# A change to a kernel

A Trainium2 kernel in Tile. Each change is traced through the code before it is run; then its result is given, and at the end why.

## The inputs

From the reference program:

~~~python
D_MODEL = 1024
BATCH = 1
SEQ = 256
DEPTH = 2
N_MIXERS = 2
GRID_W = 64
Q_BLOCK = 128
EPS = 1e-6
A_HEAD_DIM = 64
A_N_HEADS = D_MODEL // (2 * A_HEAD_DIM)
A_ROT = A_HEAD_DIM // 4
ROPE_THETA_1D = 500000.0
B_HEAD_DIM = 128
B_N_HEADS = D_MODEL // B_HEAD_DIM
B_N_KV = max(1, B_N_HEADS // 4)
B_GROUP = B_N_HEADS // B_N_KV
ROPE_THETA_AXIAL = 10000.0
D_FF = -(-8 * D_MODEL // (3 * 256)) * 256
N_A_LAYERS = (DEPTH + 1) // 2
N_B_LAYERS = DEPTH // 2
DEPTH_2 = 1
GMLP_WIDTH = 768
GMLP_GROUPS = 4
GMLP_GROUP_DIM = GMLP_WIDTH // GMLP_GROUPS
GMLP_CHUNK = 128
HEAD_DIM = 64
HEADS_PER_GROUP = 4
DILATED_GROUPS = ((128, 1), (512, 4), (2048, 16))
N_ATTN_GROUPS = 3
N_ATTN_HEADS = N_ATTN_GROUPS * HEADS_PER_GROUP
ATTN_WIDTH = N_ATTN_HEADS * HEAD_DIM
ATTN_OUT_WIDTH = HEADS_PER_GROUP * HEAD_DIM
ATTN_BLOCK = 128
ROPE_THETA = 500000.0
ROT_DIM = HEAD_DIM // 4
N_BRANCHES = 2
IN_WIDTH = 2 * GMLP_WIDTH + 3 * ATTN_WIDTH + N_BRANCHES * D_MODEL
D_FF_2 = 2816
def setup_inputs(seed=0):
    out = dict(first_inputs(seed))
    for name, value in second_inputs(seed + 1).items():
        if name != "x":
            out[name + "_2"] = value
    return out
def setup_inputs(seed=0):
    import zlib
    import numpy as np
    out = dict(_drawn_inputs(seed))
    spreads = {}
    factors = {'ada_b': 2.785,
     'norm1_g': 8.0,
     'norm2_g': 5.829,
     'a_lam_q1': 3.585,
     'a_lam_k1': 8.0,
     'a_lam_q2': 8.0,
     'a_subln_g': 8.0,
     'b_qnorm_g': 8.0,
     'b_knorm_g': 8.0,
     'mix_norm_g_2': 4.736,
     'gmlp_norm_g_2': 8.0,
     'ffn_norm_g_2': 10.926,
     'conv_b_2': 31.464,
     'final_norm_g_2': 8.064}
    for name, (base, spread) in spreads.items():
        noise = np.random.default_rng([zlib.crc32(name.encode()), seed]).standard_normal(out[name].shape)
        drawn = base * np.exp(spread * noise) if base else spread * noise
        out[name] = __import__('jax').numpy.asarray(drawn.astype(out[name].dtype))
    for name, factor in factors.items():
        out[name] = (out[name] * factor).astype(out[name].dtype)
    return out
~~~

## The kernel

This version passes the check below. Parts that the changes do not touch are left out, as marked.

~~~python
import math
from contextlib import ExitStack
import numpy as np
import concourse.bass as bass
import concourse.tile as tile
from concourse import mybir
from concourse._compat import with_exitstack
F32 = mybir.dt.float32
F32R = mybir.dt.float32r
I32 = mybir.dt.int32
AF = mybir.ActivationFunctionType
ALU = mybir.AluOpType
AX = mybir.AxisListType
PSUM = bass.MemoryType.PSUM
S = 256
UN = 1024
RB = 10
LIFT = 0
TM = 2
D = 1024
KC = 8
FC = 22
EPS = 1e-6
PI_LO = float(np.nextafter(np.float32(math.pi), np.float32(0)))
NEG = -1e30
COLS = {}
_n = 0
for _name, _w in (
    ("adab0", 48), ("adab1", 48), ("n1g0", 8), ("n1g1", 8), ("n2g0", 8), ("n2g1", 8),
    ("fing", 8), ("mixg", 8), ("ffng", 8), ("fin2g", 8), ("subg", 1), ("bs", 4),
    ("cw0", 22), ("cw1", 22), ("cw2", 22), ("cb", 22),
):
    COLS[_name] = (_n, _w)
    _n += _w
NCOL = _n
ROWS = {}
_n = 0
for _name, _w in (("lam", 256), ("qng", 128), ("kng", 128)):
    ROWS[_name] = (_n, _w)
    _n += _w
NROW = _n
CONS = {}
# ... lines 43 to 46 left out
NCON = _n
class Stream:
    def __init__(self, nc, units, raw_p, hi_p, lo_p, rb, ahead):
        self.nc, self.units = nc, units
        self.raw_p, self.hi_p, self.lo_p = raw_p, hi_p, lo_p
        self.rb, self.ahead = rb, ahead
        self.ndma = 0
        self.nconv = 0
        self.raw, self.hi, self.lo = {}, {}, {}
        self.cur = -1
    def dma(self, upto):
        while self.ndma <= min(upto, len(self.units) - 1):
            j = self.ndma
            ap = self.units[j]
            n = ap.shape[1]
            t = self.raw_p.tile([128, UN], F32, tag="raw", name="raw")
            self.last_dma = self.nc.sync.dma_start(out=t[:, :n], in_=ap)
            self.raw[j] = t
            self.ndma += 1
    def conv(self, upto, prefetch=True):
        while self.nconv <= min(upto, len(self.units) - 1):
# ... lines 68 to 70 left out
            hi = self.hi[j] = self.hi_p.tile([128, UN], F32R, tag="hi", name="hi")
            lo = self.lo[j] = self.lo_p.tile([128, UN], F32R, tag="lo", name="lo")
            raw = self.raw.pop(j)
            self.nc.scalar.copy(hi[:, :n], raw[:, :n])
            self.last_lo = self.nc.vector.tensor_tensor(lo[:, :n], raw[:, :n], hi[:, :n].bitcast(F32), op=ALU.subtract)
            self.nconv += 1
            if prefetch:
                self.dma(j + self.rb)
    def next_raw(self):
        self.cur += 1
        self.nconv += 1
        return self.raw.pop(self.cur)
    def next(self, prefetch=True):
        self.cur += 1
        self.conv(self.cur + (self.ahead if prefetch else 0), prefetch)
        return self.hi.pop(self.cur), self.lo.pop(self.cur)
class Lane:
    def __init__(self, tc, width, lift=0):
        self.tc, self.width, self.lift = tc, width, lift
        self.wait, self.act, self.done = [], [], set()
    def step(self, gen):
        with self.tc.high_priority(offset=min(self.lift, self.tc.cur_priority)) if self.lift else ExitStack():
            next(gen)
    def add(self, gen, deps=(), front=False):
        key = object()
        self.wait.insert(0 if front else len(self.wait), (key, gen, deps))
        return key
    def tick(self):
        for item in list(self.act):
            try:
                self.step(item[1])
            except StopIteration:
                self.act.remove(item)
                self.done.add(item[0])
        if len(self.act) < self.width:
            for item in self.wait:
                if all(d in self.done for d in item[2]):
                    self.wait.remove(item)
                    try:
                        self.step(item[1])
                        self.act.append(item[:2])
                    except StopIteration:
                        self.done.add(item[0])
                    break
    def busy(self):
        return bool(self.wait or self.act)
    def finish(self, keys):
        while not all(k in self.done for k in keys):
            self.tick()
@with_exitstack
def fused_blocks_kernel(ctx, tc, A, out):
    nc = tc.nc
    V, SC, T, G = nc.vector, nc.scalar, nc.tensor, nc.gpsimd
    uid = iter(range(1000))
    def pool(name, bufs=1, **kw):
        return ctx.enter_context(tc.tile_pool(name=name, bufs=bufs, **kw))
    cst = pool("cst")
    per = pool("per")
    raw_p = pool("rawp", RB)
    hi_p = pool("hip", 4)
    lo_p = pool("lop", 4)
    nrm = pool("nrm", 1)
    sq_p = pool("sqp", 3)
    mm_p = pool("mmp", 4, space=PSUM)
    at_p = pool("atp", 4, space=PSUM)
    class Phase:
        def __init__(self):
            self.st = ExitStack()
            self.pools = {}
        def __enter__(self):
            return self
        def __exit__(self, *a):
            return self.st.__exit__(*a)
        def tile(self, shape, dt, tag, bufs=1):
            if tag not in self.pools:
                self.pools[tag] = self.st.enter_context(tc.tile_pool(name=f"ph_{tag}_{next(uid)}", bufs=bufs))
            return self.pools[tag].tile(shape, dt, tag=tag, name=tag)
    def mmb():
        return mm_p.tile([128, 512], F32, tag="mm", name="mm")
    def atb():
        return at_p.tile([128, 512], F32, tag="at", name="at")
    def f32(ap):
        return ap.bitcast(F32)
    units = []
    def add_units(name, part=None):
        ap = A[name]
        for i in part or range(ap.shape[0]):
            if ap.shape[2] <= UN:
                units.append(ap[i])
                continue
            o = 0
            for k in (8, 7, 7):
                units.append(ap[i, :, o:o + k * 128])
                o += k * 128
    add_units("qkv0a")
    add_units("qkv0b")
    add_units("wo0")
    add_units("fin0")
    add_units("fout0")
    add_units("qkv1")
    add_units("wo1")
# ... lines 172 to 182 left out
    W = Stream(nc, units, raw_p, hi_p, lo_p, RB, 3)
    cb = cst.tile([128, D], F32, name="cb")
    nc.sync.dma_start(out=cb, in_=A["c"].broadcast_to([128, D]))
    cols = cst.tile([128, NCOL], F32, name="cols")
    SC.dma_start(out=cols, in_=A["cols"])
    x = per.tile([128, KC, S], F32, name="x")
    for i in range(0, KC, 4):
        nc.sync.dma_start(out=x[:, i:i + 4], in_=A["x"][:, i:i + 4])
    pos = cst.tile([128, 2], I32, name="pos")
    cons = cst.tile([128, NCON], F32, name="cons")
    rows = cst.tile([128, NROW], F32, name="rows")
    def late_inputs():
        nc.sync.dma_start(out=cons, in_=A["cons"])
        nc.sync.dma_start(out=rows, in_=A["rows"].broadcast_to([128, NROW]))
        nc.sync.dma_start(out=pos, in_=A["pos"])
    def col(name, i=0, n=None):
        o, w = COLS[name]
        return cols[:, o + i:o + (w if n is None else i + n)]
    def row(name):
        o, w = ROWS[name]
        return rows[:, o:o + w]
    def con(name):
        o, w = CONS[name]
        return cons[:, o:o + w]
    ident = con("ident")
    onesD = cst.tile([128, 128], F32, name="onesD")
    V.memset(onesD, 1.0 / D)
    ones128 = cst.tile([128, 128], F32, name="ones128")
    V.memset(ones128, 1.0 / 128)
    epsc = cst.tile([128, 1], F32, name="epsc")
    V.memset(epsc, EPS)
    hepsc = cst.tile([128, 1], F32, name="hepsc")
    V.memset(hepsc, -0.5 * EPS)
    mod = [cst.tile([128, 48], F32, name=f"mod{i}") for i in range(2)]
    ada_raw = {}
    early = ctx.enter_context(ExitStack())
    ada_p = early.enter_context(tc.tile_pool(name="adap", bufs=4))
    def ada_dma(l, u):
        t = ada_p.tile([128, D], F32, tag="ada", name="ada")
        with tc.issue_after(W.last_dma.ins) if W.ndma else ExitStack():
            nc.sync.dma_start(out=t, in_=A[f"ada{l}"][u])
        ada_raw[l, u] = t
    def ada_dot(l, u):
        w = ada_raw.pop((l, u))
        with tc.issue_after(W.last_lo.ins) if hasattr(W, "last_lo") else ExitStack():
            V.tensor_tensor_reduce(
                out=w, in0=w, in1=cb, scale=1.0, scalar=0.0, op0=ALU.mult, op1=ALU.add,
                accum_out=mod[l][:, u:u + 1],
            )
    adab = [col("adab0"), col("adab1")]
    modv = [cst.tile([128, 48], F32, name=f"modv{i}") for i in range(2)]
    def pair(t, base):
        return t[:, base:base + 16].rearrange("p (k two) -> p k two", two=2)
    def mod_shift_scale(l, base, g, k0, n):
        m, b, v = pair(mod[l], base), pair(adab[l], base), pair(modv[l], base)
        ks = slice(k0, k0 + n)
        V.tensor_tensor(v[:, ks, :], m[:, ks, :], b[:, ks, :], op=ALU.add)
        V.scalar_tensor_tensor(v[:, ks, 1], v[:, ks, 1], 1.0, g[:, ks], op0=ALU.add, op1=ALU.mult)
    def mod_gate(l, base, n=8):
        V.tensor_tensor(modv[l][:, base:base + n], mod[l][:, base:base + n], adab[l][:, base:base + n], op=ALU.add)
    def scale_col(l, base, k):
        return modv[l][:, base + 2 * k + 1:base + 2 * k + 2]
    def shift_col(l, base, k):
        return modv[l][:, base + 2 * k:base + 2 * k + 1]
    def gate_col(l, base, c):
        return modv[l][:, base + c:base + c + 1]
    tab = {"load": None, "used": []}
    def table(name):
        with ExitStack() as st:
            for i in tab["used"]:
                st.enter_context(tc.issue_after(i))
            tab["load"] = SC.preload_act_table_set(name).ins
        tab["used"] = [tab["load"]]
    def lut(*a, **k):
        with tc.issue_after(tab["load"]):
            i = SC.activation(*a, **k)
        tab["used"].append(i.ins)
        return i
    LNEXP, SILU, GELU, EXPTANH = "natural_log_exp_and_others", "silu_and_others", "gelu_and_others", "exp_and_others"
    def mm3(o, sh, sl, mh, ml, start, stop):
        T.matmul(o, lhsT=sh, rhs=mh, start=start, stop=False)
        T.matmul(o, lhsT=sh, rhs=ml, start=False, stop=False)
        T.matmul(o, lhsT=sl, rhs=mh, start=False, stop=stop)
    def rsqrt_refine(y, neg_half_a, tmp, out_y):
        V.tensor_tensor(tmp, y, y, op=ALU.mult)
        V.tensor_tensor(tmp, tmp, neg_half_a, op=ALU.mult)
        V.scalar_tensor_tensor(out_y, tmp, 1.5, y, op0=ALU.add, op1=ALU.mult)
    hh = per.tile([128, KC, S], F32R, name="hh")
    hl = per.tile([128, KC, S], F32R, name="hl")
    xa = per.tile([128, KC, S], F32, name="xa")
    nst = {}
    def norm_chunk(c, sq_scale_col=None):
        xc = x[:, c, :]
        if c == 0:
            nst["acc"] = nrm.tile([128, S], F32, tag="acc", name="acc")
            SC.activation(nst["acc"], xc, AF.Square)
        else:
            sq = sq_p.tile([128, S], F32, tag="sq", name="sq")
            SC.activation(sq, xc, AF.Square)
            if c < KC - 1:
                V.tensor_tensor(nst["acc"], nst["acc"], sq, op=ALU.add)
            else:
                nst["sq"] = sq
    def rstd_from(ss):
        y = nrm.tile([128, S], F32, tag="rs_y", name="rs_y")
        a = nrm.tile([128, S], F32, tag="rs_a", name="rs_a")
        tmp = nrm.tile([128, S], F32, tag="rs_t", name="rs_t")
        o = nrm.tile([128, S], F32, tag="rs_o", name="rs_o")
        lut(y, ss, AF.Ln, bias=epsc)
        lut(y, y, AF.Exp, scale=-0.5)
        V.tensor_scalar(a, ss, -0.5, -0.5 * EPS, op0=ALU.mult, op1=ALU.add)
        rsqrt_refine(y, a, tmp, o)
        return o
    def sum_sq():
        ss = atb()[:, :S]
        T.matmul(ss, lhsT=onesD, rhs=nst["acc"], start=True, stop=False)
        T.matmul(ss, lhsT=onesD, rhs=nst["sq"], start=False, stop=True)
        return ss
    def split_h(c, shift):
        t = xa[:, c, :]
        if shift is None:
            SC.copy(hh[:, c, :], t)
            V.tensor_tensor(hl[:, c, :], t, f32(hh[:, c, :]), op=ALU.subtract)
        else:
            SC.activation(hh[:, c, :], t, AF.Identity, bias=shift)
            V.scalar_tensor_tensor(
                hl[:, c, :], t, shift, f32(hh[:, c, :]), op0=ALU.add, op1=ALU.subtract
            )
    def update_x(c, ps, gate, a_col):
        if gate is None:
            V.tensor_tensor(x[:, c, :], ps, x[:, c, :], op=ALU.add)
        else:
            V.scalar_tensor_tensor(x[:, c, :], ps, gate, x[:, c, :], op0=ALU.mult, op1=ALU.add)
        norm_chunk(c)
        if a_col is not None:
            SC.activation(xa[:, c, :], x[:, c, :], AF.Copy, scale=a_col)
    def finish_norm(shift):
        r = rstd_from(sum_sq())
        for c in range(KC):
            V.tensor_tensor(xa[:, c, :], xa[:, c, :], r, op=ALU.mult)
            split_h(c, None if shift is None else shift(c))
    att = Lane(tc, 4, LIFT)
    ada = Lane(tc, 1)
    rate = [1.0, 0.0]
    def tick():
        att.tick()
        rate[1] += rate[0]
        while rate[1] >= 1.0:
            rate[1] -= 1.0
            ada.tick()
    need = {}
    def ada_job(l, us, after):
        def g():
            for i, u in enumerate(us):
                for v in us[i:i + 4]:
                    if (l, v) not in ada_raw:
                        ada_dma(l, v)
                ada_dot(l, u)
                yield
            after()
        return g()
    def evac_rope(ph, bank, cc, ss_):
        tm = ph.tile([128, 2, 4, 64], F32, "tm", TM)
        b = bank.rearrange("p (t n e) -> p t n e", t=2, n=4)
        SC.copy(tm[:, :, :, 16:], b[:, :, :, 16:])
        ra = ph.tile([128, 2, 4, 16], F32, "ra")
        rb = ph.tile([128, 2, 4, 16], F32, "rb")
# ... lines 350 to 360 left out
    def split_bank(bank, n, hi, lo):
        SC.copy(hi, bank[:, :n])
        V.tensor_tensor(lo, bank[:, :n], f32(hi), op=ALU.subtract)
    def trans2(ph, tm, tag, bufs=2):
        bk = atb()
        for j in range(2):
            for t in range(2):
                T.transpose(bk[:, j * 256 + t * 128:j * 256 + t * 128 + 128], tm[:, t, j * 128:(j + 1) * 128], ident)
        hi = ph.tile([128, 512], F32R, tag + "h", bufs)
        lo = ph.tile([128, 512], F32R, tag + "l", bufs)
        split_bank(bk, 512, hi, lo)
        return hi.rearrange("p (j q) -> p j q", j=2), lo.rearrange("p (j q) -> p j q", j=2)
    def trans2f(ph, tm, tag, bufs=2):
        bk = atb()
        for j in range(2):
            for t in range(2):
                T.transpose(bk[:, j * 256 + t * 128:j * 256 + t * 128 + 128], tm[:, t, j * 128:(j + 1) * 128], ident)
        o = ph.tile([128, 2, 256], F32, tag, bufs)
        SC.copy(o.rearrange("p j q -> p (j q)"), bk)
        return o
    def trans_wf(ph, p):
        bk = atb()
        for kt in range(2):
            for qt in range(2):
                T.transpose(bk[:, kt * 256 + qt * 128:kt * 256 + qt * 128 + 128], p[:, qt, kt * 128:kt * 128 + 128], ident)
        o = ph.tile([128, 2, 256], F32, "wT", 2)
        SC.copy(o.rearrange("p j q -> p (j q)"), bk)
        return o
    ropea_c = con("ropea")[:, 0:32].rearrange("p (t e) -> p t e", t=2)
    ropea_s = con("ropea")[:, 32:64].rearrange("p (t e) -> p t e", t=2)
    def proj_tok(bank):
        for u in range(2):
            wh, wl = W.next()
            w_h = wh.rearrange("p (k n) -> p k n", k=4)
            w_l = wl.rearrange("p (k n) -> p k n", k=4)
            for t in range(2):
                ts_ = slice(t * 128, t * 128 + 128)
                for k in range(4):
                    kk = 4 * u + k
                    mm3(bank[:, t * 256:t * 256 + 256], hh[:, kk, ts_], hl[:, kk, ts_], w_h[:, k], w_l[:, k],
                        kk == 0 and t == 0, kk == KC - 1 and t == 1)
            tick()
    def proj_feat(o, wh, wl, k0, kn, mh, ml, first, last):
        for k in range(kn):
            ks = slice(k * 128, k * 128 + 128)
            mm3(o, wh[:, ks], wl[:, ks], mh[:, k0 + k], ml[:, k0 + k], first and k == 0, last and k == kn - 1)
    def trans_w(ph, ws):
        bk = atb()
        for kt in range(2):
            for qt in range(2):
                T.transpose(bk[:, kt * 256 + qt * 128:kt * 256 + qt * 128 + 128], ws[qt][:, kt * 128:kt * 128 + 128], ident)
        hi = ph.tile([128, 512], F32R, "wTh", 2)
        lo = ph.tile([128, 512], F32R, "wTl", 2)
        split_bank(bk, 512, hi, lo)
        return hi.rearrange("p (j q) -> p j q", j=2), lo.rearrange("p (j q) -> p j q", j=2)
    def avmm(o, wT, vs, es):
        (wh_, wl_), (vh, vl) = wT, vs
        for kt in range(2):
            T.matmul(o, lhsT=vh[:, kt, es], rhs=wh_[:, kt], start=kt == 0, stop=False)
            T.matmul(o, lhsT=vh[:, kt, es], rhs=wl_[:, kt], start=False, stop=False)
            T.matmul(o, lhsT=vl[:, kt, es], rhs=wh_[:, kt], start=False, stop=kt == 1)
    def out_proj(oh, ol, hk, preps, l, gbase, abase):
        acc = None
        held = []
        for h in range(8):
            if acc is None:
                att.finish(preps)
                acc = [mmb() for _ in range(4)]
            att.finish([hk[h]])
            wh, wl = W.next()
            if h < 6:
                for c in range(KC):
                    cs = slice(c * 128, c * 128 + 128)
                    mm3(acc[c // 2][:, (c % 2) * 256:(c % 2) * 256 + 256], wh[:, cs], wl[:, cs], oh[:, h], ol[:, h], h == 0 and c % 2 == 0, False)
                tick()
            else:
                held.append((wh, wl))
        ada.finish([need[f"g1{l}"], need[f"s2{l}"]])
        rate[0] = 0.72
        for b in range(4):
            for c in (2 * b, 2 * b + 1):
                cs = slice(c * 128, c * 128 + 128)
                for j in range(2):
                    wh, wl = held[j]
                    mm3(acc[b][:, (c % 2) * 256:(c % 2) * 256 + 256], wh[:, cs], wl[:, cs], oh[:, 6 + j], ol[:, 6 + j], False, j == 1 and c % 2 == 1)
            for c in (2 * b, 2 * b + 1):
                update_x(c, acc[b][:, (c % 2) * 256:(c % 2) * 256 + 256], gate_col(l, gbase, c), scale_col(l, abase, c))
        tick()
    def ffn_in():
        b = mmb()
        for u in range(2):
            wh, wl = W.next()
            w_h = wh.rearrange("p (k s n) -> p k s n", k=4, s=2)
            w_l = wl.rearrange("p (k s n) -> p k s n", k=4, s=2)
            for k in range(4):
                kk = 4 * u + k
                for s in range(2):
                    mm3(b[:, s * 256:s * 256 + 256], w_h[:, k, s], w_l[:, k, s], hh[:, kk], hl[:, kk], kk == 0 and s == 0, kk == KC - 1 and s == 1)
            if u == 0:
                tick()
        return b
    def ffn_out(ffh, ffl, upd):
        for c in range(KC):
            b = atb()[:, :S]
            f = 0
            for n in (8, 7, 7):
                wh, wl = W.next()
                proj_feat(b, wh, wl, f, n, ffh, ffl, f == 0, f + n == FC)
                f += n
                if f < FC:
                    tick()
            upd(c, b)
            tick()
    def swiglu(upd, needs):
        table(SILU)
        with Phase() as ph:
            ffh = ph.tile([128, FC, S], F32R, "ffh")
            ffl = ph.tile([128, FC, S], F32R, "ffl")
            for f in range(FC):
                b = ffn_in()
                sg = ph.tile([128, S], F32, "sg", 2)
                pr = ph.tile([128, S], F32, "pr", 2)
                lut(sg, b[:, :S], AF.Silu)
                V.tensor_tensor(pr, b[:, S:], sg, op=ALU.mult)
                SC.copy(ffh[:, f], pr)
                V.tensor_tensor(ffl[:, f], pr, f32(ffh[:, f]), op=ALU.subtract)
                tick()
            ada.finish([need[n] for n in needs])
            table(LNEXP)
            ffn_out(ffh, ffl, upd)
    cc2 = cst.tile([128, 2, 16], F32, name="cc2")
    ss2 = cst.tile([128, 2, 16], F32, name="ss2")
    def rope_tables():
        rp = cst.tile([128, 2, 16], F32, name="rp")
        rn = cst.tile([128, 2, 16], F32, name="rn")
        rh = cst.tile([128, 2, 16], F32R, name="rh")
        rl = cst.tile([128, 2, 16], F32, name="rl")
        rm = cst.tile([128, 2, 16], F32, name="rm")
        posf = cst.tile([128, 2], F32, name="posf")
# ... lines 500 to 513 left out
        for _ in range(2):
# ... lines 515 to 519 left out
            for pc in pieces:
                for r_ in (f32(rh), rl):
                    V.tensor_scalar(rm, r_, -pc, None, op0=ALU.mult)
                    V.tensor_tensor(rp, rp, rm, op=ALU.add)
                yield
        V.tensor_scalar(rp, rp, PI_LO, -PI_LO, op0=ALU.min, op1=ALU.max)
        V.tensor_scalar(rm, rp, -1.0, None, op0=ALU.mult)
        V.tensor_tensor(rm, rm, rp, op=ALU.max)
# ... lines 528 to 531 left out
    table(SILU)
    lut(cb, cb, AF.Silu)
    table(LNEXP)
    def start_dma(k):
        if k < KC:
            ada_dma(0, 2 * k)
            ada_dma(0, 2 * k + 1)
            W.dma(2 * k + 1)
    start_dma(0)
    start_dma(1)
    ss0 = atb()[:, :S]
    for k in range(KC):
        SC.activation(xa[:, k, :], x[:, k, :], AF.Square)
        T.matmul(ss0, lhsT=onesD, rhs=xa[:, k, :], start=k == 0, stop=k == KC - 1)
    r0 = rstd_from(ss0)
    for k in range(KC):
        V.tensor_tensor(xa[:, k, :], x[:, k, :], r0, op=ALU.mult)
    def layer0():
        ph = Phase()
        banks = [mmb() for _ in range(4)] + [atb() for _ in range(4)]
        for k in range(KC):
            ada_dot(0, 2 * k)
            ada_dot(0, 2 * k + 1)
            start_dma(k + 2)
            if k == 3:
                late_inputs()
            mod_shift_scale(0, 0, col("n1g0"), k, 1)
            sc, sh = scale_col(0, 0, k), shift_col(0, 0, k)
            V.tensor_scalar(xa[:, k, :], xa[:, k, :], sc, sh, op0=ALU.mult, op1=ALU.add)
            SC.copy(hh[:, k, :], xa[:, k, :])
            V.tensor_tensor(hl[:, k, :], xa[:, k, :], f32(hh[:, k, :]), op=ALU.subtract)
            for g in range(2):
                w = W.next_raw()
                for t in range(2):
                    ts_ = slice(t * 128, t * 128 + 128)
                    for j in range(4):
                        T.matmul(banks[4 * g + j][:, t * 256:t * 256 + 256], lhsT=xa[:, k, ts_],
                                 rhs=w[:, j * 256:j * 256 + 256], start=k == 0 and t == 0, stop=k == KC - 1 and t == 1)
        for u in range(16, 16 + RB):
            W.dma(u)
            if u % 2 == 0 and (u - 16) // 2 < 3:
                ada_dma(0, u // 2 + 8)
        lamt = cst.tile([128, 8], F32, name="lamt")
        lj = cst.tile([128, 64], F32, name="lj")
# ... lines 576 to 582 left out
        gsub = cst.tile([128, 1], F32, name="gsub")
        V.tensor_scalar(gsub, col("subg"), 1.0 - LAM0, None, op0=ALU.mult)
        lut(lamt[:, 2:4], lamt[:, 0:2], AF.Exp)
        V.tensor_tensor(lamt[:, 4:5], lamt[:, 3:4], lamt[:, 2:3], op=ALU.subtract)
        V.tensor_scalar(lamt[:, 5:6], lamt[:, 4:5], -LAM0, None, op0=ALU.add)
        neglam = lamt[:, 5:6]
        oh = ph.tile([128, 8, S], F32R, "oh")
        ol = ph.tile([128, 8, S], F32R, "ol")
        grp = {}
        vts = {}
        def prep_a(g, q, k):
            qt = evac_rope(ph, q, ropea_c, ropea_s)
            kt = evac_rope(ph, k, ropea_c, ropea_s)
            yield
            grp[g] = trans2f(ph, qt, "qT", 4), trans2f(ph, kt, "kT", 4)
        def prep_v(g, v):
            vts[g] = ph.tile([128, 2, 256], F32, "vt", 4)
            SC.copy(vts[g].rearrange("p t e -> p (t e)"), v)
        def head_a(h):
            g, j = divmod(h, 2)
            qT, kT = grp[g]
            bks = [atb(), atb()]
            for qt in range(2):
                qs = slice(qt * 128, qt * 128 + 128)
                for c in range(2):
                    rs_ = slice(64 * c, 64 * c + 64)
                    T.matmul(bks[c][:, qt * 256:qt * 256 + 256], lhsT=qT[rs_, j, qs], rhs=kT[rs_, j], start=qt == 0, stop=qt == 1)
            st = ph.tile([128, 24], F32, "st", 4)
            p = ph.tile([128, 4, 256], F32, "p", 3)
            for c in range(2):
                V.tensor_reduce(st[:, 2 * c:2 * c + 2], bks[c].rearrange("p (q k) -> p q k", q=2), axis=AX.X, op=ALU.max)
            V.tensor_scalar(st[:, 4:8], st[:, 0:4], -0.125, None, op0=ALU.mult)
            for c in range(2):
                for qt in range(2):
                    i = 2 * c + qt
                    lut(p[:, i], bks[c][:, qt * 256:qt * 256 + 256], AF.Exp, bias=st[:, 4 + i:5 + i], scale=0.125,
                        accum_out=st[:, 8 + i:9 + i])
            V.reciprocal(st[:, 12:16], st[:, 8:12])
            V.tensor_scalar(st[:, 14:16], st[:, 14:16], neglam, None, op0=ALU.mult)
            for qt in range(2):
                SC.activation(p[:, 2 + qt], p[:, 2 + qt], AF.Copy, scale=st[:, 14 + qt:15 + qt])
                V.scalar_tensor_tensor(p[:, qt], p[:, qt], st[:, 12 + qt:13 + qt], p[:, 2 + qt], op0=ALU.mult, op1=ALU.add)
            yield
            wT = trans_wf(ph, p)
            yield
            while g not in vts:
                yield
            vt = vts[g]
            av = atb()[:, :256].rearrange("p (t e) -> p t e", t=2)
            for qt in range(2):
                for kt in range(2):
                    T.matmul(av[:, qt], lhsT=wT[:, kt, qt * 128:qt * 128 + 128], rhs=vt[:, kt, j * 128:j * 128 + 128],
                             start=qt == 0 and kt == 0, stop=qt == 1 and kt == 1)
            ao = ph.tile([128, 2, 128], F32, "ao", 2)
            for qt in range(2):
                SC.activation(ao[:, qt], av[:, qt], AF.Square, accum_out=st[:, 16 + qt:17 + qt])
            V.tensor_scalar(st[:, 16:18], st[:, 16:18], 1.0 / 128, EPS, op0=ALU.mult, op1=ALU.add)
            lut(st[:, 18:20], st[:, 16:18], AF.Ln)
            lut(st[:, 18:20], st[:, 18:20], AF.Exp, scale=-0.5)
            V.tensor_scalar(st[:, 16:18], st[:, 16:18], -0.5, None, op0=ALU.mult)
            rsqrt_refine(st[:, 18:20], st[:, 16:18], st[:, 20:22], st[:, 22:24])
            for qt in range(2):
                SC.activation(ao[:, qt], av[:, qt], AF.Copy, scale=st[:, 22 + qt:23 + qt])
            yield
            bk = atb()[:, :S]
            for qt in range(2):
                T.transpose(bk[:, qt * 128:qt * 128 + 128], ao[:, qt], ident)
            SC.activation(oh[:, h, :], bk, AF.Copy, scale=gsub)
            V.scalar_tensor_tensor(ol[:, h, :], bk, gsub, f32(oh[:, h, :]), op0=ALU.mult, op1=ALU.subtract)
        gk = {}
        hk = {}
        last = ()
        for g in range(4):
            for _ in prep_a(g, banks[g], banks[4 + g]):
                pass
        for h in range(8):
            hk[h] = att.add(head_a(h))
        att.tick()
        need["g10"] = ada.add(ada_job(0, list(range(16, 24)), lambda: mod_gate(0, 16)))
        need["s20"] = ada.add(ada_job(0, list(range(24, 40)), lambda: mod_shift_scale(0, 24, col("n2g0"), 0, 8)))
        need["g20"] = ada.add(ada_job(0, list(range(40, 48)), lambda: mod_gate(0, 40)))
        need["s11"] = ada.add(ada_job(1, list(range(0, 16)), lambda: mod_shift_scale(1, 0, col("n1g1"), 0, 8)))
        need["g11"] = ada.add(ada_job(1, list(range(16, 24)), lambda: mod_gate(1, 16)))
        need["s21"] = ada.add(ada_job(1, list(range(24, 40)), lambda: mod_shift_scale(1, 24, col("n2g1"), 0, 8)))
        need["g21"] = ada.add(ada_job(1, list(range(40, 48)), lambda: mod_gate(1, 40)))
        rate[0] = 1.2
        for g in range(4):
            b = mmb()
            proj_tok(b)
            prep_v(g, b)
        with ph:
            out_proj(oh, ol, hk, [], 0, 16, 24)
    layer0()
    finish_norm(lambda c: shift_col(0, 24, c))
    swiglu(lambda c, b: update_x(c, b, gate_col(0, 40, c), scale_col(1, 0, c)), ("g20", "s11"))
    finish_norm(lambda c: shift_col(1, 0, c))
    rb_c = con("ropeb")[:, 0:256].rearrange("p (t r e) -> p t r e", t=2, r=2)
    rb_s = con("ropeb")[:, 256:512].rearrange("p (t r e) -> p t r e", t=2, r=2)
    def layer1(ph):
        def norm_rope(bank, g):
            b = bank.rearrange("p (t n e) -> p t n e", t=2, n=2)
            tm = ph.tile([128, 2, 2, 128], F32, "tm", 2)
            st = ph.tile([128, 16], F32, "st2", 3)
            sqj = ph.tile([128, 128], F32, "sqj")
            for t in range(2):
                for n in range(2):
                    i = 2 * t + n
                    SC.activation(sqj, b[:, t, n], AF.Square, accum_out=st[:, i:i + 1])
            V.tensor_scalar(st[:, 4:8], st[:, 0:4], 1.0 / 128, EPS, op0=ALU.mult, op1=ALU.add)
            lut(st[:, 8:12], st[:, 4:8], AF.Ln)
            lut(st[:, 8:12], st[:, 8:12], AF.Exp, scale=-0.5)
            V.tensor_scalar(st[:, 4:8], st[:, 4:8], -0.5, None, op0=ALU.mult)
# ... lines 695 to 699 left out
            ra = ph.tile([128, 2, 2, 64], F32, "ra")
            rb = ph.tile([128, 2, 2, 64], F32, "rb")
# ... lines 702 to 713 left out
        def prep_k(bank):
            kt = norm_rope(bank, row("kng"))
            yield
            kv["k"] = trans2(ph, kt, "k1", 1)
        def prep_v(bank):
            vh = ph.tile([128, 2, 256], F32R, "v1h")
            vl = ph.tile([128, 2, 256], F32R, "v1l")
            split_bank(bank, 512, vh.rearrange("p t e -> p (t e)"), vl.rearrange("p t e -> p (t e)"))
            kv["v"] = vh, vl
            yield
        def prep_q(g, bank):
            qt = norm_rope(bank, row("qng"))
            yield
            grp[g] = trans2(ph, qt, "qT", 4)
        BS = 128 ** -0.5
        oh1 = ph.tile([128, 8, S], F32R, "oh")
        ol1 = ph.tile([128, 8, S], F32R, "ol")
        def head_b(h):
            g, j = divmod(h, 2)
            qh, ql = grp[g]
            kh, kl = kv["k"]
            vh, vl = kv["v"]
            n = h // 4
            bk = atb()
            p = ph.tile([128, 2, 256], F32, "p", 3)
            st = ph.tile([128, 8], F32, "st", 4)
            for qt in range(2):
                qs = slice(qt * 128, qt * 128 + 128)
                mm3(bk[:, qt * 256:qt * 256 + 256], qh[:, j, qs], ql[:, j, qs], kh[:, n], kl[:, n], True, True)
            V.tensor_reduce(st[:, 0:2], bk.rearrange("p (c k) -> p c k", c=2), axis=AX.X, op=ALU.max)
            V.tensor_scalar(st[:, 2:4], st[:, 0:2], -BS, None, op0=ALU.mult)
            for qt in range(2):
                lut(
                    p[:, qt], bk[:, qt * 256:qt * 256 + 256], AF.Exp, bias=st[:, 2 + qt:3 + qt], scale=BS,
                    accum_out=st[:, 4 + qt:5 + qt],
                )
            V.reciprocal(st[:, 6:8], st[:, 4:6])
            for qt in range(2):
                V.tensor_scalar(p[:, qt], p[:, qt], st[:, 6 + qt:7 + qt], None, op0=ALU.mult)
            yield
            wT = trans_w(ph, [p[:, 0], p[:, 1]])
            yield
            av = atb()[:, :S]
            avmm(av, wT, (vh, vl), slice(n * 128, n * 128 + 128))
            SC.copy(oh1[:, h, :], av)
            V.tensor_tensor(ol1[:, h, :], av, f32(oh1[:, h, :]), op=ALU.subtract)
        hk = {}
        qk_ = []
        b = mmb()
        proj_tok(b)
        kk = [att.add(prep_k(b))]
        b = mmb()
        proj_tok(b)
        kk.append(att.add(prep_v(b)))
        for g in range(4):
            b = mmb()
            proj_tok(b)
            q = att.add(prep_q(g, b), front=True)
            qk_.append(q)
            for j in range(2):
                hk[2 * g + j] = att.add(head_b(2 * g + j), (q, *kk))
        out_proj(oh1, ol1, hk, qk_, 1, 16, 24)
    with Phase() as ph1:
# ... lines 777 to 779 left out
    gfm = cst.tile([128, 8], F32, name="gfm")
    V.tensor_tensor(gfm, col("fing"), col("mixg"), op=ALU.mult)
    def upd_final(c, b):
# ... lines 783 to 787 left out
        if c == 0:
            nst["acc2"] = nrm.tile([128, S], F32, tag="acc2", name="acc2")
            SC.activation(nst["acc2"], xc, AF.Square)
        else:
            sq = sq_p.tile([128, S], F32, tag="sq", name="sq")
            SC.activation(sq, xc, AF.Square)
            if c < KC - 1:
                V.tensor_tensor(nst["acc2"], nst["acc2"], sq, op=ALU.add)
            else:
                nst["sq2"] = sq
    swiglu(upd_final, ("g21",))
    while ada.busy():
        ada.tick()
    early.close()
    s1 = sum_sq()
    s2 = atb()[:, :S]
    T.matmul(s2, lhsT=onesD, rhs=nst["acc2"], start=True, stop=False)
    T.matmul(s2, lhsT=onesD, rhs=nst["sq2"], start=False, stop=True)
    r1 = rstd_from(s1)
    r1s = nrm.tile([128, S], F32, tag="r1s", name="r1s")
    V.tensor_copy(r1s, r1)
    m2 = nrm.tile([128, S], F32, tag="m2", name="m2")
# ... lines 810 to 819 left out
    yah = ph2.tile([128, 6, S], F32R, "yah")
    yal = ph2.tile([128, 6, S], F32R, "yal")
    v2h = ph2.tile([128, 2, 768], F32R, "v2h")
    v2l = ph2.tile([128, 2, 768], F32R, "v2l")
    ybh = ph2.tile([128, 2, S], F32R, "ybh")
    ybl = ph2.tile([128, 2, S], F32R, "ybl")
    with Phase() as ph:
        wsm = ph.tile([128, 4, 128], F32, "wsm")
        wsh = ph.tile([128, 4, 128], F32R, "wsh")
        wsl = ph.tile([128, 4, 128], F32R, "wsl")
        gmg = ph.tile([128, 768], F32, "gmg")
# ... lines 831 to 837 left out
        vz = ph.tile([128, 2, 768], F32, "vz")
        uz = ph.tile([128, 2, 768], F32, "uz")
        vnh = ph.tile([128, 2, 768], F32R, "vnh")
        vnl = ph.tile([128, 2, 768], F32R, "vnl")
        table(GELU)
        for i in range(6):
            b = mmb()
            proj_tok(b)
            dst = (vz if i < 3 else uz)[:, :, (i % 3) * 256:(i % 3) * 256 + 256]
            lut(dst, b.rearrange("p (t n) -> p t n", t=2), AF.Gelu)
        def spatial():
            st = ph.tile([128, 16], F32, "st2")
            sj = ph.tile([128, 768], F32, "sj")
# ... lines 851 to 859 left out
            for t in range(2):
                V.scalar_tensor_tensor(vz[:, t], vz[:, t], st[:, 8 + t:9 + t], gmg, op0=ALU.mult, op1=ALU.mult)
                SC.copy(vnh[:, t], vz[:, t])
                V.tensor_tensor(vnl[:, t], vz[:, t], f32(vnh[:, t]), op=ALU.subtract)
                yield
            for g in range(4):
                bk = atb()
                o = bk[:, :384].rearrange("p (t n) -> p t n", t=2)
                gs = slice(g * 192, g * 192 + 192)
                mm3(o, wsh[:, g], wsl[:, g], vnh[:, :, gs], vnl[:, :, gs], True, True)
                V.scalar_tensor_tensor(uz[:, :, gs], o, col("bs", g, 1), uz[:, :, gs], op0=ALU.add, op1=ALU.mult)
                if g % 2:
                    yield
            for j in range(3):
                bk = atb()
                for i in range(2):
                    for t in range(2):
# ... lines 877 to 880 left out
                if j < 2:
                    yield
        sp = att.add(spatial())
        for i in range(3):
            b = mmb()
            proj_tok(b)
            bs3 = b.rearrange("p (t n) -> p t n", t=2)
            vs = slice(i * 256, i * 256 + 256)
            SC.copy(v2h[:, :, vs], bs3)
            V.tensor_tensor(v2l[:, :, vs], bs3, f32(v2h[:, :, vs]), op=ALU.subtract)
        att.finish([sp])
    def attention2(ph):
        qk2 = {}
        masks = ph.tile([128, 1152], F32, "masks")
        G.dma_start(out=masks, in_=A["masks"])
        mask0, mask1 = masks[:, 0:384], masks[:, 384:1152]
        def prep_c(p, g, bank):
            tm = evac_rope(ph, bank, cc2, ss2)
            yield
            bk = atb()
            for j in range(2):
                for t in range(2):
                    T.transpose(bk[:, j * 256 + t * 128:j * 256 + t * 128 + 128], tm[:, t, j * 128:(j + 1) * 128], ident)
            hi = ph.tile([128, 512], F32R, f"c{g}h")
            lo = ph.tile([128, 512], F32R, f"c{g}l")
            split_bank(bk, 512, hi, lo)
            qk2[p, g] = hi.rearrange("p (j q) -> p j q", j=2), lo.rearrange("p (j q) -> p j q", j=2)
        def slot_c(s):
            p, j = divmod(s, 2)
            rs_ = slice(64 * j, 64 * j + 64)
            st = ph.tile([128, 16], F32, "st2", 2)
            e0 = ph.tile([128, 384], F32, "e0")
            e1 = ph.tile([128, 768], F32, "e1")
            b0 = atb()
            for g in range(3):
                hi, lo = qk2[p, g]
                mm3(b0[:, g * 128:g * 128 + 256], hi[rs_, 0, 0:128], lo[rs_, 0, 0:128], hi[rs_, 1], lo[rs_, 1], True, True)
            V.tensor_tensor_reduce(out=e0, in0=b0[:, :384], in1=mask0, scale=1.0, scalar=-3e38, op0=ALU.add, op1=ALU.max,
                                   accum_out=st[:, 0:1])
            b1 = atb()
            b2 = atb()
            for g in range(3):
                hi, lo = qk2[p, g]
                o = b1[:, g * 256:g * 256 + 256] if g < 2 else b2[:, :256]
                mm3(o, hi[rs_, 0, 128:256], lo[rs_, 0, 128:256], hi[rs_, 1], lo[rs_, 1], True, True)
            V.tensor_tensor_reduce(out=e1[:, :512], in0=b1, in1=mask1[:, :512], scale=1.0, scalar=-3e38, op0=ALU.add,
                                   op1=ALU.max, accum_out=st[:, 1:2])
            V.tensor_tensor_reduce(out=e1[:, 512:], in0=b2[:, :256], in1=mask1[:, 512:], scale=1.0, scalar=-3e38,
                                   op0=ALU.add, op1=ALU.max, accum_out=st[:, 2:3])
            V.tensor_tensor(st[:, 1:2], st[:, 1:2], st[:, 2:3], op=ALU.max)
            V.tensor_scalar(st[:, 2:4], st[:, 0:2], -0.125, None, op0=ALU.mult)
            lut(e0, e0, AF.Exp, bias=st[:, 2:3], scale=0.125, accum_out=st[:, 4:5])
            lut(e1, e1, AF.Exp, bias=st[:, 3:4], scale=0.125, accum_out=st[:, 5:6])
            V.reciprocal(st[:, 6:8], st[:, 4:6])
            V.tensor_scalar(e0, e0, st[:, 6:7], None, op0=ALU.mult)
            V.tensor_scalar(e1, e1, st[:, 7:8], None, op0=ALU.mult)
            yield
            for g in range(3):
                hi = ph.tile([128, 2, S], F32R, "wzh", 2)
                lo = ph.tile([128, 2, S], F32R, "wzl", 2)
                G.memset(f32(hi[:, 1, 0:128]), 0.0)
                G.memset(f32(lo[:, 1, 0:128]), 0.0)
                bk = atb()
                T.transpose(bk[:, 0:128], e0[:, g * 128:g * 128 + 128], ident)
                T.transpose(bk[:, 128:256], e1[:, g * 256:g * 256 + 128], ident)
                T.transpose(bk[:, 256:384], e1[:, g * 256 + 128:g * 256 + 256], ident)
                if g == 2:
                    att.done.add(("slot", s))
                SC.copy(hi[:, 0, :], bk[:, 0:256])
                SC.copy(hi[:, 1, 128:], bk[:, 256:384])
                V.tensor_tensor(lo[:, 0, :], bk[:, 0:256], f32(hi[:, 0, :]), op=ALU.subtract)
                V.tensor_tensor(lo[:, 1, 128:], bk[:, 256:384], f32(hi[:, 1, 128:]), op=ALU.subtract)
                yield
                if g == 0:
                    av = atb()[:64, :S]
                hd = g * 4 + s
                vs = slice(hd * 64, hd * 64 + 64)
                for kt in range(2):
                    a, z = g == 0 and kt == 0, g == 2 and kt == 1
                    T.matmul(av, lhsT=v2h[:, kt, vs], rhs=hi[:, kt], start=a, stop=False)
                    T.matmul(av, lhsT=v2h[:, kt, vs], rhs=lo[:, kt], start=False, stop=False)
                    T.matmul(av, lhsT=v2l[:, kt, vs], rhs=hi[:, kt], start=False, stop=z)
            SC.copy(ybh[rs_, p, :], av)
            V.tensor_tensor(ybl[rs_, p, :], av, f32(ybh[rs_, p, :]), op=ALU.subtract)
        att.done.add(("slot", -1))
        gts = ph.tile([128, 16, S], F32, "gts")
        prev = ()
        for p in range(2):
            kk = []
            for g in range(3):
                b = mmb()
                proj_tok(b)
                kk.append(att.add(prep_c(p, g, b), prev, front=True))
            prev = tuple(att.add(slot_c(s), (*kk, ("slot", s - 1))) for s in (2 * p, 2 * p + 1))
            for u in range(4 * p, 4 * p + 4):
                b = mmb()
                for s in range(2):
                    wh, wl = W.next()
                    proj_feat(b[:, s * 256:s * 256 + 256], wh, wl, 0, 8, hh, hl, True, True)
                    tick()
                lut(gts[:, 2 * u:2 * u + 2].rearrange("p a b -> p (a b)"), b, AF.Tanh, scale=0.5)
        while att.busy():
            att.tick()
        for c in range(KC):
            wh, wl = W.next()
            b = mmb()
            proj_feat(b[:, :256], wh, wl, 0, 6, yah, yal, True, True)
            proj_feat(b[:, 256:], wh[:, 768:], wl[:, 768:], 0, 2, ybh, ybl, True, True)
            mab = ph.tile([128, 2, S], F32, "tm", 2)
# ... lines 990 to 1000 left out
    for c in range(KC):
        wh, wl = W.next()
        b = atb()[:, :S]
        proj_feat(b, wh, wl, 0, 8, hh, hl, True, True)
        update_x(c, b, None, col("ffng", c, 1))
        tick()
    finish_norm(None)
    with Phase() as ph:
        ffh = ph.tile([128, FC, S], F32R, "ffh")
        ffl = ph.tile([128, FC, S], F32R, "ffl")
        table(GELU)
        for f in range(FC):
            b = ffn_in()
            cv = ph.tile([128, S], F32, "sg", 2)
            pr = ph.tile([128, S], F32, "pr", 2)
# ... lines 1016 to 1030 left out
def _layout(i):
# ... lines 1032 to 1071 left out
    def kcols(w, starts):
        v = w.reshape(2, 4, 128, -1)
        u = np.stack([v[:, :, :, s:s + 256].transpose(0, 2, 1, 3) for s in starts])
        return f(u.reshape(2 * len(starts), 128, 1024))
    qkv = f(i["a_w_qkv"])[0]
    o["qkv0a"] = f(qkv.reshape(8, 128, 3, D)[:, :, :2].transpose(0, 2, 1, 3).reshape(16, 128, D))
# ... lines 1078 to 1081 left out
    def gate_up(w):
        v = w.reshape(2, 4, 128, 2, FC, 128)
        return f(v.transpose(4, 0, 2, 1, 3, 5).reshape(2 * FC, 128, 1024))
    def chunks(w):
        k = w.shape[0] // 128
        return f(w.reshape(k, 128, 8, 128).transpose(2, 1, 0, 3).reshape(8, 128, k * 128))
# ... lines 1088 to 1106 left out
def _masks():
    q, k = np.arange(S)[:, None], np.arange(S)[None, :]
    dist = q - k
    m = []
    for window, dil in ((128, 1), (512, 4), (2048, 16)):
        ok = (dist >= 0) & (dist % dil == 0) & (dist // dil <= window // dil)
        m.append(np.where(ok, 0.0, NEG))
    m0 = np.concatenate([a[:128, :128] for a in m], axis=1)
    m1 = np.concatenate([a[128:] for a in m], axis=1)
    return np.ascontiguousarray(np.concatenate([m0, m1], axis=1).astype(np.float32))
def _consts():
# ... lines 1118 to 1120 left out
    def angles(pos, half, theta):
        fr = np.float32(theta) ** (-np.arange(half, dtype=np.float32) / np.float32(half))
        a = (pos[:, None] * fr[None, :].astype(np.float32)).astype(np.float32).astype(np.float64)
        co, si = np.cos(a), np.sin(a)
        return np.concatenate([co, co], 1), np.concatenate([-si, si], 1)
# ... lines 1126 to 1129 left out
    cr, sr = angles(rpos, 32, 10000.0)
    cc, sc = angles(cpos, 32, 10000.0)
    c["ropeb"] = np.concatenate([tok(np.concatenate([cr, cc], 1)), tok(np.concatenate([sr, sc], 1))], axis=1)
    fr = np.float32(500000.0) ** (-np.arange(0, 16, 2, dtype=np.float32) / np.float32(16))
    c["ifreq"] = np.broadcast_to(fr[None, :], (128, 8))
    return np.ascontiguousarray(np.concatenate([c[n] for n in CONS], axis=1).astype(np.float32))
def kernel(**inputs):
# ... lines 1137 to 1141 left out
    aps = {
        n: nc.dram_tensor(f"in_{n}", a.shape, mybir.dt.from_np(a.dtype), kind="ExternalInput").ap()
        for n, a in arrays.items()
    }
    o = nc.dram_tensor("out_0", (128, KC, S), F32, kind="ExternalOutput").ap()
# ... lines 1147 to 1152 left out
~~~

## The check

Each version is built for the chip and then run in the instruction-level simulator with its race detector on. The run must end, and the outputs must be finite and agree with the reference within bounds. A version can fail by a data race, a semaphore race, a deadlock, NaN or inf, wrong values, a read of memory that it has not written, or a refusal by the build. The simulator fills memory that was never written with NaN and refuses most reads of bytes that still belong to an earlier tile. Tile gives a tile its slot at its first write; tiles of one tag take their slots in the order in which the code first writes them, while other ready work may be reordered; a deadlock over slots is found when the kernel is built.

## Change 1, to the kernel above

~~~diff
--- before.py
+++ after.py
@@ -17,6 +17,8 @@
 RB = 10
 LIFT = 0
 TM = 2
+LAG = (2, 1, 1)
+PACE0 = 0.6
 D = 1024
 KC = 8
 FC = 22
@@ -87,6 +89,7 @@
 class Lane:
     def __init__(self, tc, width, lift=0):
         self.tc, self.width, self.lift = tc, width, lift
+        self.pace, self.credit = 1.0, 0.0
         self.wait, self.act, self.done = [], [], set()
     def step(self, gen):
         with self.tc.high_priority(offset=min(self.lift, self.tc.cur_priority)) if self.lift else ExitStack():
@@ -102,16 +105,20 @@
             except StopIteration:
                 self.act.remove(item)
                 self.done.add(item[0])
-        if len(self.act) < self.width:
+        self.credit = min(self.credit + self.pace, 1.0 + self.pace)
+        while self.credit >= 1.0 and len(self.act) < self.width:
             for item in self.wait:
                 if all(d in self.done for d in item[2]):
                     self.wait.remove(item)
+                    self.credit -= 1.0
                     try:
                         self.step(item[1])
                         self.act.append(item[:2])
                     except StopIteration:
                         self.done.add(item[0])
                     break
+            else:
+                break
     def busy(self):
         return bool(self.wait or self.act)
     def finish(self, keys):
@@ -132,7 +139,8 @@
     nrm = pool("nrm", 1)
     sq_p = pool("sqp", 3)
     mm_p = pool("mmp", 4, space=PSUM)
-    at_p = pool("atp", 4, space=PSUM)
+    at_p = pool("atp", 2, space=PSUM)
+    sc_p = pool("scp", 2, space=PSUM)
     class Phase:
         def __init__(self):
             self.st = ExitStack()
@@ -149,6 +157,8 @@
         return mm_p.tile([128, 512], F32, tag="mm", name="mm")
     def atb():
         return at_p.tile([128, 512], F32, tag="at", name="at")
+    def scb():
+        return sc_p.tile([128, 512], F32, tag="sc", name="sc")
     def f32(ap):
         return ap.bitcast(F32)
     units = []
@@ -548,7 +558,7 @@
         V.tensor_tensor(xa[:, k, :], x[:, k, :], r0, op=ALU.mult)
     def layer0():
         ph = Phase()
-        banks = [mmb() for _ in range(4)] + [atb() for _ in range(4)]
+        banks = [b() for b in (atb, mmb, mmb, scb) * 2]
         for k in range(KC):
             ada_dot(0, 2 * k)
             ada_dot(0, 2 * k + 1)
@@ -601,7 +611,7 @@
         def head_a(h):
             g, j = divmod(h, 2)
             qT, kT = grp[g]
-            bks = [atb(), atb()]
+            bks = [scb(), scb()]
             for qt in range(2):
                 qs = slice(qt * 128, qt * 128 + 128)
                 for c in range(2):
@@ -622,9 +632,11 @@
             for qt in range(2):
                 SC.activation(p[:, 2 + qt], p[:, 2 + qt], AF.Copy, scale=st[:, 14 + qt:15 + qt])
                 V.scalar_tensor_tensor(p[:, qt], p[:, qt], st[:, 12 + qt:13 + qt], p[:, 2 + qt], op0=ALU.mult, op1=ALU.add)
-            yield
+            for _ in range(LAG[0]):
+                yield
             wT = trans_wf(ph, p)
-            yield
+            for _ in range(LAG[1]):
+                yield
             while g not in vts:
                 yield
             vt = vts[g]
@@ -643,7 +655,8 @@
             rsqrt_refine(st[:, 18:20], st[:, 16:18], st[:, 20:22], st[:, 22:24])
             for qt in range(2):
                 SC.activation(ao[:, qt], av[:, qt], AF.Copy, scale=st[:, 22 + qt:23 + qt])
-            yield
+            for _ in range(LAG[2]):
+                yield
             bk = atb()[:, :S]
             for qt in range(2):
                 T.transpose(bk[:, qt * 128:qt * 128 + 128], ao[:, qt], ident)
@@ -657,6 +670,8 @@
                 pass
         for h in range(8):
             hk[h] = att.add(head_a(h))
+        att.pace = PACE0
+        att.credit = 1.0
         att.tick()
         need["g10"] = ada.add(ada_job(0, list(range(16, 24)), lambda: mod_gate(0, 16)))
         need["s20"] = ada.add(ada_job(0, list(range(24, 40)), lambda: mod_shift_scale(0, 24, col("n2g0"), 0, 8)))
@@ -672,6 +687,7 @@
             prep_v(g, b)
         with ph:
             out_proj(oh, ol, hk, [], 0, 16, 24)
+        att.pace = 1.0
     layer0()
     finish_norm(lambda c: shift_col(0, 24, c))
     swiglu(lambda c, b: update_x(c, b, gate_col(0, 40, c), scale_col(1, 0, c)), ("g20", "s11"))
@@ -734,7 +750,7 @@
             kh, kl = kv["k"]
             vh, vl = kv["v"]
             n = h // 4
-            bk = atb()
+            bk = scb()
             p = ph.tile([128, 2, 256], F32, "p", 3)
             st = ph.tile([128, 8], F32, "st", 4)
             for qt in range(2):
@@ -911,14 +927,14 @@
             st = ph.tile([128, 16], F32, "st2", 2)
             e0 = ph.tile([128, 384], F32, "e0")
             e1 = ph.tile([128, 768], F32, "e1")
-            b0 = atb()
+            b0 = scb()
             for g in range(3):
                 hi, lo = qk2[p, g]
                 mm3(b0[:, g * 128:g * 128 + 256], hi[rs_, 0, 0:128], lo[rs_, 0, 0:128], hi[rs_, 1], lo[rs_, 1], True, True)
             V.tensor_tensor_reduce(out=e0, in0=b0[:, :384], in1=mask0, scale=1.0, scalar=-3e38, op0=ALU.add, op1=ALU.max,
                                    accum_out=st[:, 0:1])
-            b1 = atb()
-            b2 = atb()
+            b1 = scb()
+            b2 = scb()
             for g in range(3):
                 hi, lo = qk2[p, g]
                 o = b1[:, g * 256:g * 256 + 256] if g < 2 else b2[:, :256]
~~~

### Trace

1. The hunks, in order.
 - Constants `LAG = (2, 1, 1)` and `PACE0 = 0.6`.
 - `Lane.__init__` gains `pace, credit`.
 - `Lane.tick` may start several jobs while `credit >= 1.0`.
 - Pool `atp` goes from 4 to 2 PSUM buffers, and a new pool `scp` has 2, tag "sc".
 - New helper `scb()`.
 - layer0 `banks` becomes `(atb, mmb, mmb, scb) * 2`.
 - head_a scores move to `scb`; its three yields become loops over `LAG`.
 - layer0 sets `att.pace = PACE0` and `att.credit = 1.0` before the first tick, and `att.pace = 1.0` at its end.
 - head_b `bk` and slot_c `b0, b1, b2` move to `scb`.

2. PSUM space. Each tile is [128, 512] fp32, 2048 bytes per partition, one bank. Before: 4 + 4. After: 4 + 2 + 2 = 8. The Trainium skill's PSUM page gives 8 banks of 2 KiB, so the sum is exactly full and fits.

3. `Lane.tick` control flow. Can the `while` spin for ever? Each pass either starts a job and subtracts 1.0, or the `for` ends without a break and its `else: break` leaves. An empty `wait` also reaches that `else`. Removal from `self.wait` is followed by `break` from the `for`, so the mutated list is not iterated further. With pace 1.0 the credit is at least 1.0 on each tick, at most 2.0, so one or two starts. With pace 0.6 the cap is 1.6, so at most one start. `finish` calls `tick` repeatedly and credit keeps rising, so a slow pace cannot stop it.

4. layer0 banks. The order is index 0 at, 1 mm, 2 mm, 3 sc, 4 at, 5 mm, 6 mm, 7 sc: 2 at, 4 mm, 2 sc. `ss0 = atb()` comes first and takes one at slot. Does index 4 wait on something behind it? It needs `ss0` released; its readers are in `rstd_from(ss0)`, and `r0` feeds `xa`, which every bank matmul reads. The chain runs forward. First writes at k=0 go g=0, j=0..3, then g=1, the same order as the list.

5. Draining those banks. `prep_a(g, banks[g], banks[4 + g])` pairs at/at, mm/mm, mm/mm, sc/sc. g=0 evacuates both at banks in `evac_rope` (its later lines are left out) before `trans2f` asks for `atb()`. So the transposes find both at slots freed by earlier code. For g=1 to 3 each `trans2f` bank is freed by its own `SC.copy`. "tm" has 2 buffers, filled by q and k and emptied by those transposes before the next g. The first `head_a` needs two sc slots, freed by g=3, also earlier in code. Had the at banks been paired with g=3, g=0 would have stuck; the pairing avoids it.

6. head_a timing, per head started at tick T: scores at T, nothing at T+1, `trans_wf` at T+2, av at T+3, last step at T+4. Tick 0: credit 1.6, head 0 starts, 0.6 left. Tick 1: 1.2, head 1. Tick 2: 0.8, none; head 0 transposes. Tick 3: 1.4, head 2. Starts then come at about 0.6 per tick.
 - "p", 3 buffers: live from T to T+2, and active jobs step before new starts, so at most two are live.
 - "wT", 2 buffers: T+2 to T+3; `act` keeps start order, so the older head's av precedes the younger's transposes.
 - "st", 4 buffers: width is 4.
 - "ao", 2 buffers: T+3 to T+4.

7. Does a head stall at `while g not in vts` with wT held? `proj_tok` ticks twice per g: ticks 1 and 2, then `prep_v(0)`. Head 0 reaches av at tick 3 and finds vts[0]. vts[1] follows tick 4; head 2 (started at 3) needs it at 6. vts[2] follows tick 6; head 4 starts at about 6 and needs it at about 9. vts[3] follows tick 8, head 6 later still. None waits there.

8. Two at slots in layer0's heads: `trans_wf` bank, `av` and the final `bk` are each allocated and fully read inside one step, so no at tile crosses a yield. `bks` takes both sc slots and its readers, the max and the four Exp, are in the same step. The next head waits only on earlier code.
 - out_proj's four `mmb()` need the V banks, which `prep_v` has already copied; heads take no mm.

9. layer1 at pace 1.0, possibly two starts in a tick. Two heads started at T write two "p" (of 3). At T+1 both `trans_w` fill "wTh"/"wTl" (2 each); new heads start afterwards. At T+2 both `avmm` come before the new head's transposes. `bk = scb()` lives inside its step. Prep jobs start no later than before, since at least one start per tick remains available, so mm banks are not held longer. norm_rope's omitted lines are not judged.

10. slot_c and sc: `b0` is read by its reduce before `b1` and `b2` are first written. Slots: b0 → sc0, b1 → sc1, b2 → sc0 after that reduce. Both are read in the same step. Bound operands: one PSUM input and an SBUF mask, legal for VectorE.

11. slot_c and at is tighter: `if g == 0: av = atb()[:64, :S]` lives across the yields of g=1 and g=2. Sequence: bk(g0) slot A, av slot B, bk(g1) A, bk(g2) A. Can a second job take a slot meanwhile? The next slot is allowed by `att.done.add(("slot", s))` at g=2; its first step uses sc only. On the following tick slot s is stepped first and its `ybh`/`ybl` reads end av, then slot s+1 writes its bk. prep_c for p=1 has `prev` as dependency, that is both slots finished. So the maximum is av plus one bk, two banks.
 - Double starts of prep_c: two "tm" written, both transposed next tick before a third begins; 2 buffers suffice.
 - e0/e1 with one buffer: the next start comes after the g=2 transposes in the code.

12. Other at users. `ffn_out` and the later projection hold one `b` per c, read by `upd` before the next need. `s1` and `s2` hold both slots together; `rstd_from(s1)` then releases s1. Lines 810 to 819 are left out. spatial uses each `bk` before the next, as far as printed. No printed place holds three.

13. Ordering and values. The operands and matmul flags are unchanged, only banks and issue times differ. Tile orders accesses by tile; tiles live at the same time own separate banks, and a slot stays held until its tile's last access, so PE writes and ACT/DVE reads on one bank are waited on. No new memory is read unwritten.

14. Forecast: no fault follows from the printed lines. The riskiest new access is slot_c's long-lived `av` in a two-bank pool, closed by the `("slot", s - 1)` and `prev` dependencies together with stepping active jobs first. A remaining small risk is a slot deadlock in the left-out lines.

Verdict before the run: it passes the check (chance of passing: 87 in 100).

### Result

The version passed the check.

## Why change 1 passed

A near version deadlocked:

~~~text
DeadlockException: Deadlock detected!
Tile tm_500 (needed by I-501, InstTensorCopy from kernel.py::357) is waiting for a slot of tag 'tm' (without tag= or offset=, a tile's tag is its name) of pool 'ph_tm_2' (bufs=2); all of that tag's slots are held by tm_458, tm_472.
Tile at_480 (needed by I-481, InstMatmult from kernel.py::387) is waiting for a slot of tag 'at' (without tag= or offset=, a tile's tag is its name) of pool 'atp' (bufs=2); all of that tag's slots are held by at_175, at_176.
[cut]
~~~

From that version to this one:

~~~diff
--- before.py
+++ after.py
@@ -559,5 +559,5 @@
     def layer0():
         ph = Phase()
-        banks = [mmb() for _ in range(4)] + [scb(), scb(), atb(), atb()]
+        banks = [b() for b in (atb, mmb, mmb, scb) * 2]
         for k in range(KC):
             ada_dot(0, 2 * k)
~~~

The tight place is `prep_a` in layer0 with `at_p` cut to two slots. `trans2f` takes `bk = atb()` while projection banks may still hold both. `banks = [b() for b in (atb, mmb, mmb, scb) * 2]` gives `prep_a(g, banks[g], banks[4 + g])` the pairs at/at, mm/mm, mm/mm, sc/sc. Group 0 therefore evacuates both at banks through `evac_rope` before its own transposes ask for that tag.

The near version listed four mm, two sc, two at, so the pairs were mm/sc, mm/sc, mm/at, mm/at. Its message fits: a transpose needing `at_480` waits while `at_175` and `at_176`, likely those two projection banks, hold every slot. They are emptied only by groups 2 and 3. Their "tm" tiles come later in code order than `tm_500`, so they cannot be written before it. The evacuation writing `tm_500` waits on the two "tm" slots held by `tm_458` and `tm_472`, likely group 0's q and k, which are released only by the blocked transposes. That closes the cycle.

That a slot is taken at first write comes from the checker's description; that it stays held until its tile's last access is how Tile releases tiles, and the message fits it. The later two-bank risk, slot_c's `av` held across yields, is kept to `av` plus one `bk` by the `("slot", s - 1)` and `prev` dependencies.

The trace in hindsight. The forecast was right. Step 5 decided it: it paired the banks and foresaw that at banks paired with a late group would stick group 0, which the near run shows with groups 2 and 3.

Recounted: eight PSUM banks; head starts at ticks 0, 1 and 3; av at T+3; one `av` plus one `bk` in slot_c.

Step 5 rests on left-out lines of `evac_rope`, step 9 sets `norm_rope` aside, and step 12 relies partly on unprinted lines. The pass settles step 14's doubt about a slot deadlock in the build; it settles nothing about the chip.

To carry over. When a PSUM pool is cut and long-lived banks are spread over pools, check that the first consumer step that allocates from a full pool has itself already drained that pool's banks, and follow the other small pools (here "tm") that would close a cycle.
